# Retention rewritten from a full decay-matrix product to two 512-token halves with a carried state, decay folded into the values and the norm's epsilon, and the head pipeline re-paced

A Trainium2 kernel in Tile, reviewed for correctness before it was run.

## The reference

~~~python
import jax, jax.numpy as jnp
from jax import lax
import numpy as np
D_MODEL = 1024
BATCH = 1
SEQ = 1024
DEPTH = 1
MIX_WIDTH = D_MODEL
POOL_WIDTH = MIX_WIDTH // 2
POOL_WINDOWS = (2, 4, 8, 16)
N_POOL_GROUPS = len(POOL_WINDOWS)
POOL_GROUP_DIM = POOL_WIDTH // N_POOL_GROUPS
RET_WIDTH = MIX_WIDTH - POOL_WIDTH
RET_HEADS = 4
RET_HEAD_DIM = RET_WIDTH // RET_HEADS
RET_CHUNK = 128
ROPE_BASE = 10000.0
IN_WIDTH = POOL_WIDTH + 4 * RET_WIDTH
D_FF = 2816
EPS = 1e-6
kernel_name = "macaron_pool_retention_hybrid"
def rmsnorm(x, gain):
    xf = x.astype(jnp.float32)
    y = xf * lax.rsqrt(jnp.mean(xf * xf, axis=-1, keepdims=True) + EPS)
    return (y * gain.astype(jnp.float32)).astype(x.dtype)
def swiglu(x, w1, w3, w2):
    return (jax.nn.silu(x @ w1) * (x @ w3)) @ w2
def pool_mixer(u, pool_w, pool_scale):
    B, S, _ = u.shape
    ug = u.reshape(B, S, N_POOL_GROUPS, POOL_GROUP_DIM)
    t = jnp.arange(1, S + 1, dtype=jnp.float32)
    outs = []
    for gi, w in enumerate(POOL_WINDOWS):
        xg = ug[:, :, gi, :]
        cs = lax.cumsum(xg.astype(jnp.float32), axis=1)
        csp = jnp.pad(cs, ((0, 0), (w, 0), (0, 0)))
        window_sum = csp[:, w:, :] - csp[:, :S, :]
        count = jnp.minimum(t, float(w))[None, :, None]
        pooled = (window_sum / count).astype(u.dtype) - xg
        outs.append(pooled @ pool_w[gi])
    return jnp.concatenate(outs, axis=-1) * pool_scale
def rope_tables(S, D):
    inv_freq = 1.0 / (ROPE_BASE ** (jnp.arange(0, D, 2, dtype=jnp.float32) / D))
    ang = jnp.arange(S, dtype=jnp.float32)[:, None] * inv_freq[None, :]
    return jnp.cos(ang), jnp.sin(ang)
def apply_rope(t, cos, sin):
    t1, t2 = jnp.split(t, 2, axis=-1)
    c = cos[None, :, None, :]
    s = sin[None, :, None, :]
    return jnp.concatenate([t1 * c - t2 * s, t1 * s + t2 * c], axis=-1)
def retention(q, k, v, g, gain):
    B, S, _ = q.shape
    H, D, C = RET_HEADS, RET_HEAD_DIM, RET_CHUNK
    NC = S // C
    dt = q.dtype
    def heads(t):
        return t.astype(jnp.float32).reshape(B, S, H, D)
    cos, sin = rope_tables(S, D)
    qh = apply_rope(heads(q), cos, sin)
    kh = apply_rope(heads(k), cos, sin) * (D ** -0.5)
    vh = heads(v)
    def chunks(t):
        return t.reshape(B, NC, C, H, D).transpose(0, 3, 1, 2, 4)
    qc, kc, vc = chunks(qh), chunks(kh), chunks(vh)
    log_gamma = jnp.log1p(-jnp.exp2(-5.0 - jnp.arange(H, dtype=jnp.float32)))
    pos = jnp.arange(C, dtype=jnp.float32)
    rel = pos[:, None] - pos[None, :]
    intra_decay = jnp.where(rel[None] >= 0,
                            jnp.exp(log_gamma[:, None, None] * jnp.maximum(rel, 0.0)[None]),
                            0.0)
    scores = jnp.einsum('bhncd,bhnsd->bhncs', qc, kc) * intra_decay[None, :, None]
    o_intra = jnp.einsum('bhncs,bhnse->bhnce', scores, vc)
    k_tail = jnp.exp(log_gamma[:, None] * (C - 1 - pos)[None, :])
    kv = jnp.einsum('bhnsd,bhnse->nbhde', kc * k_tail[None, :, None, :, None], vc)
    chunk_decay = jnp.exp(log_gamma * C)[None, :, None, None]
    def step(R, kv_n):
        return chunk_decay * R + kv_n, R
    _, R_prev = lax.scan(step, jnp.zeros((B, H, D, D), jnp.float32), kv)
    q_head = jnp.exp(log_gamma[:, None] * (pos + 1.0)[None, :])
    o_cross = jnp.einsum('bhncd,nbhde->bhnce', qc * q_head[None, :, None, :, None], R_prev)
    o = (o_intra + o_cross).transpose(0, 2, 3, 1, 4).reshape(B, S, H, D)
    o = o * lax.rsqrt(jnp.mean(o * o, axis=-1, keepdims=True) + EPS)
    o = o.reshape(B, S, H * D) * gain.astype(jnp.float32)
    return (jax.nn.silu(g.astype(jnp.float32)) * o).astype(dt)
def setup_inputs(seed: int = 0) -> dict:
    key = jax.random.key(seed)
    ks = jax.random.split(key, 20)
    f32 = jnp.float32
    def nrm(k, shape, fan_in):
        return jax.random.normal(k, shape, f32) * (fan_in ** -0.5)
    def gain(k, shape):
        return 1.0 + 0.05 * jax.random.normal(k, shape, f32)
    L = DEPTH
    return {
        "x": jax.random.normal(ks[0], (BATCH, SEQ, D_MODEL), f32),
        "ffn1_norm": gain(ks[1], (L, D_MODEL)),
        "ffn1_w1": nrm(ks[2], (L, D_MODEL, D_FF), D_MODEL),
        "ffn1_w3": nrm(ks[3], (L, D_MODEL, D_FF), D_MODEL),
        "ffn1_w2": nrm(ks[4], (L, D_FF, D_MODEL), D_FF),
        "mix_norm": gain(ks[5], (L, D_MODEL)),
        "w_in": nrm(ks[6], (L, D_MODEL, IN_WIDTH), D_MODEL),
        "pool_w": nrm(ks[7], (L, N_POOL_GROUPS, POOL_GROUP_DIM, POOL_GROUP_DIM), POOL_GROUP_DIM),
        "pool_scale": gain(ks[8], (L, POOL_WIDTH)),
        "ret_norm": gain(ks[9], (L, RET_WIDTH)),
        "w_out": nrm(ks[10], (L, MIX_WIDTH, D_MODEL), MIX_WIDTH),
        "ffn2_norm": gain(ks[11], (L, D_MODEL)),
        "ffn2_w1": nrm(ks[12], (L, D_MODEL, D_FF), D_MODEL),
        "ffn2_w3": nrm(ks[13], (L, D_MODEL, D_FF), D_MODEL),
        "ffn2_w2": nrm(ks[14], (L, D_FF, D_MODEL), D_FF),
        "final_norm": gain(ks[15], (D_MODEL,)),
    }
def reference(x, ffn1_norm, ffn1_w1, ffn1_w3, ffn1_w2, mix_norm, w_in, pool_w, pool_scale,
              ret_norm, w_out, ffn2_norm, ffn2_w1, ffn2_w3, ffn2_w2, final_norm):
    h = x
    for l in range(DEPTH):
        h = h + 0.5 * swiglu(rmsnorm(h, ffn1_norm[l]), ffn1_w1[l], ffn1_w3[l], ffn1_w2[l])
        u = rmsnorm(h, mix_norm[l])
        proj = u @ w_in[l]
        u_pool, q, k, v, g = jnp.split(
            proj, [POOL_WIDTH, POOL_WIDTH + RET_WIDTH, POOL_WIDTH + 2 * RET_WIDTH,
                   POOL_WIDTH + 3 * RET_WIDTH], axis=-1)
        a = pool_mixer(u_pool, pool_w[l], pool_scale[l])
        b = retention(q, k, v, g, ret_norm[l])
        h = h + jnp.concatenate([a, b], axis=-1) @ w_out[l]
        h = h + 0.5 * swiglu(rmsnorm(h, ffn2_norm[l]), ffn2_w1[l], ffn2_w3[l], ffn2_w2[l])
    return rmsnorm(h, final_norm)
_drawn_inputs = setup_inputs
def setup_inputs(seed=0):
    import zlib
    import numpy as np
    out = dict(_drawn_inputs(seed))
    spreads = {}
    factors = {'ret_norm': 3.411, 'ffn2_norm': 3.474}
    for name, (base, spread) in spreads.items():
        noise = np.random.default_rng([zlib.crc32(name.encode()), seed]).standard_normal(out[name].shape)
        drawn = base * np.exp(spread * noise) if base else spread * noise
        out[name] = __import__('jax').numpy.asarray(drawn.astype(out[name].dtype))
    for name, factor in factors.items():
        out[name] = (out[name] * factor).astype(out[name].dtype)
    return out
~~~

## The kernel before

This version passed the check below.

Parts that the change does not touch are left out, as marked.

~~~python
from collections import deque
from contextlib import ExitStack
from itertools import chain
import concourse.bass as bass
import concourse.tile as tile
from concourse import mybir
from concourse._compat import with_exitstack
F32 = mybir.dt.float32
F32R = mybir.dt.float32r
AF = mybir.ActivationFunctionType
ALU = mybir.AluOpType
PSUM = bass.MemoryType.PSUM
DRAM = bass.MemoryType.DRAM
P = 128
T = 1024
D = 1024
FF = 2816
NK = D // P
NF = FF // P
NP = NF // 2
HT = 512
EPS = 1e-6
HEADS = 4
WINDOWS = (2, 4, 8, 16)
U = 512
PAD = 16
SPARE = 32
LEAD = 4
AHEAD = 3
N_PLAIN = 3
STEPS = (
    ("11", "11", 0, True),
    ("12", "21", 1, True),
    ("s2", "t2", 0, False),
    ("s1", "t1", 2, True),
    ("s3", "t3", 0, False),
    ("s4", "22", 2, False),
    ("22", "t4", 0, False),
)
TS = {"t2": 0, "t1": 1, "t4": 2, "t3": 3}
GS = {"t3": 0, "t1": 1, "t4": 2, "t2": 3}
BLOCKS = {"11": 0, "12": 1, "21": 2, "22": 3}
@with_exitstack
def block(ctx, tc, a):
    nc = tc.nc
    const = ctx.enter_context(tc.tile_pool(name="const", bufs=1))
    edge = ctx.enter_context(tc.tile_pool(name="edge", bufs=1, side="right"))
    nc.vector.memset(edge.tile([P, 248], F32, name="edge")[:, :1], 0.0)
    rp = ctx.enter_context(tc.tile_pool(name="rp", bufs=1))
    wp = ctx.enter_context(tc.tile_pool(name="wp", bufs=3))
    tp = ctx.enter_context(tc.tile_pool(name="tp", bufs=1))
    pp = ctx.enter_context(tc.tile_pool(name="pp", bufs=8, space=PSUM))
    dp = ctx.enter_context(tc.tile_pool(name="dp", bufs=1, space=DRAM))
    ones = const.tile([P, P], F32R, name="ones")
    raw = wp.tile([P, U], F32, name="raw", tag="raw")
    nc.vector.memset(raw[:, :P], 1.0)
    nc.scalar.copy(ones, raw[:, :P])
    cols = const.tile([P, 40], F32, name="cols")
    g_ffn1, g_mix, g_ffn2, g_fin = (cols[:, 8 * i:8 * i + 8] for i in range(4))
    g_ret, s_pool = cols[:, 32:36], cols[:, 36:40]
    invc = const.tile([P, 16], F32, name="invc")
    rcol = const.tile([P, NK], F32, name="rcol")
    nc.vector.memset(const.tile([P, SPARE], F32, name="spare")[:, :1], 0.0)
    def ps(n=HT):
        t = pp.tile([P, HT], F32, name="ps", tag="ps")
        return t[:, :n]
    def split(src, hi, lo):
        nc.scalar.copy(hi, src)
        nc.vector.tensor_tensor(out=lo, in0=src, in1=hi.bitcast(F32), op=ALU.subtract)
    def sub(out, x, y):
        nc.vector.tensor_tensor(out=out, in0=x, in1=y, op=ALU.subtract)
    early = {}
    def fetch(*key, into=None):
        if key not in early:
            raw = wp.tile([P, U], F32, name="raw", tag="raw")
            nc.sync.dma_start(out=raw, in_=a[key[0]][key[1:]])
            early[key] = into or tuple(wp.tile([P, U], F32R, name="w" + p, tag="w" + p) for p in "hl")
            split(raw, *early[key])
    def unit(*key, then=None):
        fetch(*key)
        if then:
            fetch(*then)
        return early.pop(key)
    def mm3(out, l, r, start, stop, chained=False):
        (lh, ll), (rh, rl) = l, r
        nc.tensor.matmul(out, lh, rh, start=start, stop=False, skip_group_check=chained)
        nc.tensor.matmul(out, ll, rh, start=False, stop=False, skip_group_check=chained)
        nc.tensor.matmul(out, lh, rl, start=False, stop=stop, skip_group_check=chained)
    def cut(pair, *idx):
        return tuple(x[idx] for x in pair)
    def blk(pair, i):
        return cut(pair, slice(None), slice(i * P, i * P + P))
    def halves(n=2):
        return [slice(i * T // n, (i + 1) * T // n) for i in range(n)]
    HV = halves()
    temps = [None]
    def short(tag, w, dt=F32):
        return temps[0](tag, dt)[:, :w]
    def rstd(r, n):
        w = r.shape[-1]
        hi, lo = short("n0", w, F32R), short("n1", w, F32R)
        split(r, hi, lo)
        yield
        o = ps(w)
        nc.tensor.matmul(o, ones, hi, start=True, stop=False)
        nc.tensor.matmul(o, ones, lo, start=False, stop=True)
        yield from root(o, r, n)
    def root(o, r, n):
        w = r.shape[-1]
        v = short("n2", w)
        nc.vector.tensor_scalar(out=v, in0=o, scalar1=1.0 / n, scalar2=EPS, op0=ALU.mult, op1=ALU.add)
        yield
        nc.scalar.activation(r, v, AF.Abs_reciprocal_sqrt)
        yield
        s = short("rs", w)
        nc.vector.tensor_tensor(out=s, in0=r, in1=r, op=ALU.mult)
        nc.vector.tensor_tensor(out=s, in0=s, in1=v, op=ALU.mult)
        nc.vector.tensor_scalar(out=s, in0=s, scalar1=-0.5, scalar2=1.5, op0=ALU.mult, op1=ALU.add)
        nc.vector.tensor_tensor(out=r, in0=r, in1=s, op=ALU.mult)
    class Norm:
        def __init__(self, sq):
            self.r = rp.tile([P, T], F32, name="r", tag="r")
            self.sq, self.n = sq, 0
        def add(self, x, sl, first, eng=None):
            w = sl.stop - sl.start
            if first:
# ... lines 127 to 130 left out
            nc.scalar.activation(sq, x, AF.Square)
            (eng or nc.vector).tensor_tensor(out=self.r[:, sl], in0=self.r[:, sl], in1=sq, op=ALU.add)
        def finish(self, sl):
            for _ in rstd(self.r[:, sl], D):
                pass
        def last(self, x, sl, n):
            first = not hasattr(self, "o")
            if first:
                self.o = ps(sl.stop - sl.start)
                nc.tensor.matmul(self.o, ones.bitcast(F32), self.r[:, sl], start=True, stop=False)
            self.n += 1
            sq = self.sq(self.n)[:, :sl.stop - sl.start]
            nc.scalar.activation(sq, x, AF.Square)
            if not first:
                nc.tensor.matmul(self.o, ones.bitcast(F32), self.prev, start=False, stop=False)
            self.prev = sq
            if n == 0:
                nc.tensor.matmul(self.o, ones.bitcast(F32), sq, start=False, stop=True)
                for _ in root(self.o, self.r[:, sl], D):
                    pass
    def scale_split(x, gain, hi, lo):
        nc.scalar.activation(hi, x, AF.Copy, scale=gain)
        nc.vector.scalar_tensor_tensor(
            out=lo, in0=x, scalar=gain, in1=hi.bitcast(F32), op0=ALU.mult, op1=ALU.subtract
        )
    class Weights:
        def __init__(self, sets, into):
            self.into, self.pools = into, None
            self.units, self.tiles = [], []
            for n, (src, names) in enumerate(sets):
                at = len(self.units)
                if names is SEVEN:
                    src, i = src
                    for b, need in (("21", 0), ("11", 0), ("12", 1), ("22", 0)):
                        self.tiles.append(((n, b), at + need, a[src][i, BLOCKS[b]]))
                    self.units += [(n, name, False) for name in SEVEN]
                else:
                    for k, (i, b) in enumerate(names):
# ... lines 169 to 173 left out
        def load(self, upto):
            while self.loaded < len(self.tiles) and self.tiles[self.loaded][1] <= upto:
                key, _, part = self.tiles[self.loaded]
                pool = wp if self.pools is None or self.n_raw % 5 < 3 else self.pools
                self.n_raw += self.pools is not None
                t = self.raw[key] = pool.tile([P, U], F32, name="raw", tag="raw")
                nc.sync.dma_start(out=t, in_=part)
                self.loaded += 1
        def slot(self, kept):
            if kept and self.into and self.at - self.last_at >= 4:
                return self.into(self.at - self.last_at - 4)
            pool = wp if self.pools is None or self.n_slot % 5 < 3 else self.pools
            self.n_slot += 1
            return tuple(pool.tile([P, U], F32R, name="w" + p, tag="w" + p) for p in "hl")
        def make(self):
            n, name, kept = self.units[self.at]
            self.load(self.at + AHEAD)
            key = (n, *name) if isinstance(name, tuple) else (n, name)
            split(self.raw[(n, "s2") if name == "s4" else key], *(pair := self.slot(kept)))
            self.ready[self.at] = pair
            if name in ("11", "12", "s2", "s1"):
                out, x, y = {"11": ("s1", "21", "22"), "12": ("s2", "s1", "11"), "s2": ("s3", "11", "21"),
                             "s1": ("s2", "s2", "12")}[name]
                if name != "s1":
                    self.raw[n, out] = self.pools.tile([P, U], F32, name="S", tag="S")
                nc.vector.tensor_tensor(out=self.raw[n, out], in0=self.raw[n, x], in1=self.raw[n, y], op=ALU.add)
            self.at += 1
        def upto(self, i):
# ... lines 202 to 205 left out
    SEVEN = tuple(s[0] for s in STEPS)
    class Ffn:
# ... lines 208 to 222 left out
        def ctile(self):
            return self.fl.tile([P, 3, HT], F32, name="c", tag="c")
        def otile(self, name="o", dt=F32):
            return self.fl.tile([P, 2, HT], dt, name=name, tag="o", bufs=6)
        def plain(self):
            for c in ("11", "21", "22"):
                self.p[c] = self.fl.tile([P, 2, 4, HT], F32R, name="p" + c, tag="p" + c)
            self.p["12"] = self.fl.tile([P, 2, 4, HT], F32R, name="p12", tag="gt")
# ... lines 231 to 252 left out
        def sums(self, j):
# ... lines 254 to 259 left out
            g = self.tt[j] = tp.tile([P, 2, 4, HT], F32R, name=f"t{j}", tag=f"t{j}")
# ... lines 261 to 272 left out
        def up_plain(self, fb, r, feed=None, hooks={}):
# ... lines 274 to 292 left out
            def scaled(w):
                for h, sl in enumerate(HV):
                    nc.vector.tensor_tensor(out=gq[:, at + h] if w else c[:, h], in0=acc[w][h], in1=r[:, sl], op=ALU.mult)
            def mult():
                x = gq[:, at:at + 2]
                nc.vector.scalar_tensor_tensor(out=x, in0=x, scalar=-1.0, in1=c[:, 0:2], op0=ALU.mult, op1=ALU.mult)
# ... lines 299 to 307 left out
        def gq_of(self, fb):
            if fb % 2 == 0:
                self.gq = self.fl.tile([P, 4, HT], F32, name="gq", tag="gq")
            return self.gq
        def gated(self, fb):
            gq = self.gq
            n = fb // 2
            if n >= NP - 2:
                def room():
                    tag = ("gt", "p11")[n - NP + 2]
                    self.gl[n] = self.fl.tile([P, 2, 4, HT], F32R, name="gl", tag=tag)
# ... lines 319 to 326 left out
            def first():
                self.gt = self.fl.tile([P, 2, 4, HT], F32R, name="gt", tag="gt")
                self.gp = self.gpool.tile([P, 2, 3, HT], F32R, name="gp", tag="gp")
# ... lines 330 to 408 left out
        def last(self, runs, fill, done):
            y = [self.fl.tile([P, 4, 2, HT], F32, name="y", tag=t) for t in ("p21", "p22")]
# ... lines 411 to 449 left out
    def fl_pool(name):
        return tc.tile_pool(name=name, bufs=1, reuse_waits="tile")
    def wb_pool(name):
        return tc.tile_pool(name=name, bufs=2, reuse_waits="tile", side="right")
    class Extra:
        def __init__(self, pool):
            self.pool = pool
        def tile(self, shape, dt, name, tag):
            return self.pool.tile(shape, dt, name=name, tag=tag, bufs={"raw": 2, "S": 3}.get(tag, 2))
    hq = dp.tile([2, 2, 4, P, HT], F32, name="h_dram", tag="h_dram")
# ... lines 460 to 466 left out
    nc.scalar.dma_start(out=cols, in_=a["cols"])
    nc.scalar.dma_start(out=invc, in_=a["invc"])
    f1.plain()
    temps[0] = f1.temps()
    n1 = Norm(None)
    sq1 = fl.tile([P, 2, T], F32, name="sq", tag="gq")
    two = [n1.r, f1.otile("r1").rearrange("p h t -> p (h t)")]
    xin = [tp.tile([P, 4, 2, HT], F32, name="x", tag=t) for t in ("t3", "t2")]
    xin = [xin[k // 4][:, k % 4] for k in range(NK)]
    def x_load(k):
        nc.sync.dma_start(out=xin[k], in_=a["x"][k // 4, :, k % 4].rearrange("h p t -> p h t"))
    nc.sync.dma_start(out=xin[0][:, 0], in_=a["x"][0, 0, 0])
    def feed1(step):
        if step == 0:
            return
        if step >= NK:
            square(step - NK)
            return
        for n in {1: (3,), 2: (4, 5), 3: (6, 7)}.get(step, ()):
            x_load(n)
        x_split(step)
    def square(k):
# ... lines 489 to 491 left out
        else:
            sq = sq1[:, k - 2] if k < 4 else f1.otile("sq").rearrange("p h t -> p (h t)")
            nc.scalar.activation(sq, x, AF.Square)
            nc.gpsimd.dma_start(out=two[k % 2], in_=sq, accum_op=ALU.add)
    def x_split(k):
        for h in range(2):
            scale_split(xin[k][:, h], g_ffn1[:, k:k + 1], *f1.part(f"{k // 4 + 1}{h + 1}", k % 4))
    def first_ups(f, r, feed, hooks):
        for fb in range(N_PLAIN):
# ... lines 501 to 503 left out
    def finish_both(n, f):
        if n is n1:
            nc.vector.tensor_tensor(out=two[0], in0=two[0], in1=two[1], op=ALU.add)
        for sl in HV:
            temps[0] = f.temps()
# ... lines 509 to 511 left out
    f1.w.upto(0)
    nc.sync.dma_start(out=xin[0][:, 1], in_=a["x"][0, 1, 0])
    x_load(1)
    x_load(2)
    x_split(0)
    def early_hooks(n, f, load, first=False):
        hooks = {(1, 1): lambda: finish_both(n, f)} if first else {(1, 0): lambda: finish_both(n, f)}
        for j, at in enumerate(((1, 2), (2, 0), (2, 2), (2, 3))):
            def hook(j=j):
                if first:
                    for d in range(3 * j, min(3 * j + 3, NK)):
                        tc.keep_in_program_order(nc.sync.dma_start(
                            out=hq[d // 4, :, d % 4].rearrange("h p t -> p h t"), in_=xin[d]
                        ))
# ... lines 526 to 531 left out
        return hooks
    first_ups(f1, n1.r, feed1, early_hooks(n1, f1, lambda t, d: xin[d], True))
    def body(f, r):
        for kind, i in f.seq[N_PLAIN:]:
# ... lines 536 to 542 left out
    def done1(y, d, ri):
        if not um:
            for m in range(4):
                t = tp.tile([P, 2, 2, T], F32R, name=f"um{m}", tag=f"t{m}")
                um.extend((t[:, i, 0], t[:, i, 1]) for i in range(2))
            sq = fl.tile([P, 2, T], F32, name="sq", tag="gq")
            nm[0] = Norm(lambda n: sq[:, n % 2])
        nc.gpsimd.dma_start(out=hq[d // 4, :, d % 4].rearrange("h p t -> p h t"), in_=y[d].rearrange("p (h t) -> p h t", h=2))
        scale_split(y[d], g_mix[:, d:d + 1], um[d][0], um[d][1])
        nm[0].add(y[d], slice(0, T), d == 0)
        if d == 6:
            fetch("w_t", 3, 0)
# ... lines 555 to 559 left out
    u, r = um, nm[0].r
    cr = tc.tile_pool(name="cr", bufs=1, reuse_waits="tile", side="right")
    cpool = cr.__enter__()
    ma = tc.tile_pool(name="ma", bufs=1, reuse_waits="tile")
    pool = ma.__enter__()
    temps[0] = lambda tag, dt: pool.tile([P, HT], dt, name=tag, tag="t1" if tag == "rs" else tag, bufs=2 if tag == "rs" else 1)
    cat = [None] * 8
    cosr = pool.tile([P, T], F32, name="cosr")
    sinr = pool.tile([P, T], F32, name="sinr")
    r_dram = dp.tile([1, T], F32, name="r_dram", tag="r_dram")
    blks = [("w_t", b, kk) for b in (3, 2, 1, 0, 4, 8, 12, 5, 9, 13, 6, 10, 14, 7, 11, 15) for kk in range(2)]
    follow = dict(zip(blks, blks[1:] + [("w_o", 0, 1)]))
    follow["w_t", 12, 1] = ("w_v", 0, 0)
    follow["w_t", 14, 1] = ("w_v", 1, 0)
    def proj(blk, evac, late=None):
        acc = [ps() for _ in HV]
        for kk in range(2):
            wu = unit("w_t", blk, kk, then=follow["w_t", blk, kk])
            for k in range(4):
                kb = 4 * kk + k
                st = cut(wu, slice(None), slice(k * P, k * P + P))
                for h, sl in enumerate(HV):
                    mm3(acc[h], st, cut(u[kb], slice(None), sl), kb == 0, kb == NK - 1)
                if late and kb in late:
                    late[kb]()
                if kb < NK - 1:
                    yield
        for h, sl in enumerate(HV):
            evac(sl, acc[h])
        yield
    def run(gen, n=None):
        while n is None or n > 0:
            if next(gen, run) is run:
                return
            n = None if n is None else n - 1
    def proj_v(pair):
        vh = pool.tile([P, NK, 256], F32R, name="vh", tag="vh")
        vl = pool.tile([P, NK, 256], F32R, name="vl", tag="vl")
        for t0 in (0, 4):
            acc = [ps(256) for _ in range(4)]
            for q in range(4):
                last = ("w_t", 5 + 2 * pair, 0) if t0 else ("w_v", pair, 0)
                wu = unit("w_v", pair, q, then=("w_v", pair, q + 1) if q < 3 else last)
                for kb in (2 * q, 2 * q + 1):
                    rhs = cut(wu, slice(None), slice(kb % 2 * 256, kb % 2 * 256 + 256))
                    for i, o in enumerate(acc):
                        tb = t0 + i
                        mm3(o, cut(u[kb], slice(None), slice(tb * P, tb * P + P)), rhs, kb == 0, kb == NK - 1)
            for i, o in enumerate(acc):
                tb = t0 + i
                scale_split(o, rcol[:, tb:tb + 1], vh[:, tb], vl[:, tb])
        return vh, vl
    def rope(name):
        n = 2 if name == "q" else 1
        w, bufs = (HT, 3) if name == "q" else (T, 2)
        out = [
            tuple(pool.tile([P, w], F32R, name=name + p, tag=name + p, bufs=bufs) for p in "hl") for _ in range(n)
        ]
        todo = []
        def evac(sl, o):
            e = pool.tile([P, HT], F32, name="e", tag="e", bufs=2)
            f = pool.tile([P, HT], F32, name="f", tag="t1", bufs=2)
            nc.vector.tensor_tensor(out=e, in0=o, in1=cosr[:, sl], op=ALU.mult)
            nc.scalar.copy(f[0:64], o[64:128])
            nc.scalar.copy(f[64:128], o[0:64])
            nc.gpsimd.tensor_tensor(out=f, in0=f, in1=sinr[:, sl], op=ALU.mult)
            nc.gpsimd.tensor_tensor(out=e, in0=e, in1=f, op=ALU.add)
            todo.append((e, cut(out[0], slice(None), sl) if n == 1 else out[sl.start // HT]))
        def late():
            e, pair = todo.pop(0)
            split(e, *pair)
        return out, evac, late
    def gate():
        sg = pool.tile([P, T], F32, name="sg", tag="sg", bufs=2)
        def evac(sl, o):
            nc.vector.tensor_tensor(out=sg[:, sl], in0=o, in1=r[:, sl], op=ALU.mult)
            nc.scalar.activation(sg[:, sl], sg[:, sl], AF.Silu)
        return sg, evac
    acc, parts, decs = {}, {}, {}
    def scores(hd, h, j):
        if hd not in decs:
            decs[hd] = pool.tile([P, T], F32, name="dec", tag="dec", bufs=1)
            nc.sync.dma_start(out=decs[hd], in_=a["decay"][hd])
        q, k = qs[hd][h], ks[hd][0]
        at = max(0, j * P - h * HT)
        n, off = HT - at, h * HT + at - j * P
        s = ps(n)
        mm3(s, cut(k, slice(None), slice(j * P, j * P + P)), cut(q, slice(None), slice(at, HT)), True, True)
        e = pool.tile([P, HT], F32, name="p", tag="t0", bufs=2)[:, :n]
        ph = pool.tile([P, HT], F32R, name="ph", tag="ph", bufs=2)[:, :n]
        pl = pool.tile([P, HT], F32R, name="pl", tag="pl", bufs=2)[:, :n]
        nc.vector.tensor_tensor(out=e, in0=s, in1=decs[hd][:, off:off + n], op=ALU.mult)
        split(e, ph, pl)
        parts[hd, h, j] = (ph, pl), at
    def values(hd, h, j):
        if j == 0:
            acc[hd, h] = ps()
        p, at = parts.pop((hd, h, j))
        vs = slice(hd % 2 * P, hd % 2 * P + P)
        mm3(acc[hd, h][:, at:], cut(vs_of[hd // 2], slice(None), j, vs), p, j == 0, j == 4 * h + 3)
    def close(hd, h):
        if h == 0:
            if hd == HEADS - 1:
                cat[4 + hd] = cat_tile(7)
            else:
                cat[4 + hd] = tuple(cpool.tile([P, T], F32R, name=f"c{p}{hd}") for p in "hl")
        sl, o = HV[h], acc.pop((hd, h))
        y, ro = (pool.tile([P, HT], F32, name=n, tag=n, bufs=b) for n, b in (("y", 1), ("ro", 2)))
        nc.scalar.activation(ro, o, AF.Square)
        nc.vector.scalar_tensor_tensor(
            out=y, in0=o, scalar=g_ret[:, hd:hd + 1], in1=sgs[hd][:, sl], op0=ALU.mult, op1=ALU.mult
        )
        yield from rstd(ro, P)
        nc.vector.tensor_tensor(out=y, in0=y, in1=ro, op=ALU.mult)
        split(y, *cut(cat[4 + hd], slice(None), sl))
    cats = {}
    def cat_tile(i):
        m = i // 2
        if m not in cats:
            cats[m] = tp.tile([P, 2, 2, T], F32R, name=f"cat{m}", tag=f"t{m}")
        return cats[m][:, i % 2, 0], cats[m][:, i % 2, 1]
    pool_dram = dp.tile([4, P, T], F32, name="pool_dram", tag="pool_dram")
    wpu = unit("pool_w")
    def pool_in(gi):
        w = WINDOWS[gi]
        t = pool.tile([P, T + 64], F32, name="pu", tag="vh")
        nc.vector.memset(t[:, 0:PAD], 0.0)
        out = []
        def evac(sl, o):
            nc.vector.tensor_tensor(out=t[:, PAD + sl.start:PAD + sl.stop], in0=o, in1=r[:, sl], op=ALU.mult)
            if sl is not HV[-1]:
                return
            cur, step = t, 1
            for lv in range(gi + 1):
                nxt = pool.tile([P, T + 64], F32, name="pw", tag=("vl", "dec")[lv % 2])
                lo = 2 << lv
                nc.vector.tensor_tensor(
                    out=nxt[:, lo:PAD + T], in0=cur[:, lo:PAD + T], in1=cur[:, lo - step:PAD + T - step], op=ALU.add
                )
                cur, step = nxt, step * 2
            x, s = t[:, PAD:PAD + T], cur[:, PAD:PAD + T]
            nc.vector.tensor_tensor(out=s[:, :w], in0=s[:, :w], in1=invc[:, :w], op=ALU.mult)
            nc.vector.tensor_tensor(out=x[:, :w], in0=s[:, :w], in1=x[:, :w], op=ALU.subtract)
            nc.vector.scalar_tensor_tensor(
                out=x[:, w:], in0=s[:, w:], scalar=1.0 / w, in1=x[:, w:], op0=ALU.mult, op1=ALU.subtract
            )
            hi, lo = tuple(pool.tile([P, T], F32R, name="e" + p, tag="k" + p, bufs=2) for p in "hl")
            split(x, hi, lo)
            out.extend((hi, lo))
        return out, evac
    def pool_out(gi, e):
        for h, sl in enumerate(HV):
            o = ps()
            mm3(o, cut(wpu, slice(None), slice(gi * P, gi * P + P)), cut(e, slice(None), sl), True, True)
            s = pool.tile([P, HT], F32, name="po", tag="t0", bufs=2)
            nc.scalar.activation(s, o, AF.Copy, scale=s_pool[:, gi:gi + 1])
# ... lines 716 to 718 left out
    for n, gi in enumerate((3, 2, 1, 0)):
        es[gi], ev = pool_in(gi)
        begun.append(proj(gi, ev))
        run(begun[-1], NK - 1)
        if n < 2:
            nm[0].finish(HV[n])
        if n > 0:
            run(chain(*begun))
            begun = []
        if n == 1:
            nc.sync.dma_start(out=cosr, in_=a["cos"])
            nc.sync.dma_start(out=sinr, in_=a["sin"])
            nc.gpsimd.tensor_tensor(out=cosr, in0=cosr, in1=r, op=ALU.mult)
            nc.gpsimd.tensor_tensor(out=sinr, in0=sinr, in1=r, op=ALU.mult)
            nc.sync.dma_start(out=r_dram, in_=r[0:1, :])
            nc.sync.dma_start(out=rcol, in_=r_dram.rearrange("o (c p) -> p (o c)", p=P))
    qs, ks, sgs, vs_of, late_ks = {}, {}, {}, {}, []
    def heads_proj(hd):
        qs[hd], eq, late = rope("q")
        yield from proj(4 + hd, eq)
        ks[hd], ek, late_k = rope("k")
        yield from proj(8 + hd, ek, {5: late, 7: late})
        sgs[hd], eg = gate()
        late_ks.append(late_k)
        yield from proj(12 + hd, eg, {5: late_k})
    first = heads_proj(0)
    pool_out(3, es[3])
    run(first, NK)
    pool_out(2, es[2])
    run(first, NK)
    pool_out(1, es[1])
    run(first)
    vs_of[0] = proj_v(0)
    pool_out(0, es[0])
    wo = {}
    early_kb, rest = (4, 5), (0, 1, 2, 3, 6)
    calls = [(d, kbs) for kbs in (early_kb, rest) for d in range(2)]
    calls += [(2, range(7)), (3, range(7)), (0, (7,)), (1, (7,)), (4, range(NK)), (2, (7,)), (5, range(NK)), (3, (7,))]
    calls += [(6, range(NK)), (7, range(NK))]
    plan = [("w_o", d, n) for d, kbs in calls for n in dict.fromkeys(kb // 4 for kb in kbs)]
    def w_out(d, kbs):
        begun = d in wo
        if not begun:
            wo[d] = [ps() for _ in HV]
        at = None
        for kb in kbs:
            if kb // 4 != at:
                at, wu = kb // 4, unit(*plan.pop(0), then=plan[0] if plan else None)
                if len(plan) > 1 and d > 2:
                    fetch(*plan[1])
            st = cut(wu, slice(None), slice(kb % 4 * P, kb % 4 * P + P))
            for h, sl in enumerate(HV):
                mm3(wo[d][h], st, cut(cat[kb], slice(None), sl), not begun, kb == NK - 1)
            begun = True
            yield
    def pool_back():
        for gi in range(4):
            cat[gi] = cat_tile(gi)
            for sl in HV:
                raw = wp.tile([P, U], F32, name="raw", tag="raw")
                nc.sync.dma_start(out=raw, in_=pool_dram[gi, :, sl])
                split(raw, cat[gi][0][:, sl], cat[gi][1][:, sl])
                yield
    steps = [(hd, h, j) for hd in range(HEADS) for h in range(2) for j in range(4 * (h + 1))]
    closing = []
    fill = heads_proj(1)
    run(fill, 2)
    scores(*steps[0])
    for i, (hd, h, j) in enumerate(steps):
        if h == j == 0:
            if 0 < hd < 3:
                fill = heads_proj(hd + 1)
            elif hd == 3:
                back = pool_back()
                fill = chain(*(w_out(*call) for call in calls[:4]))
        if i + 1 < len(steps):
            scores(*steps[i + 1])
        if h == 0 and j == 2:
            late_ks.pop(0)()
        n = 2 if hd < 3 or i % 12 < 2 else 1
        if hd == 3:
            run(back, n)
        run(fill, n)
        values(hd, h, j)
        for c in closing:
            if c[0][0] == i:
                run(c[1], 1)
                c[0].pop(0)
        closing = [c for c in closing if c[0]]
        if j == 4 * h + 3:
            closing.append(([i + 2, i + 3, i + 4], close(hd, h)))
            run(closing[-1][1], 1)
            if h:
                run(fill)
                if hd == 1:
                    vs_of[1] = proj_v(1)
    fill = chain(w_out(*calls[4]), w_out(*calls[5]))
    run(fill, 3)
    run(closing[0][1], 1)
# ... lines 818 to 824 left out
    def into(n):
        if "t" not in keep:
            keep["t"] = tp.tile([P, 4, 2, U], F32R, name="wk", tag="t1")
# ... lines 828 to 831 left out
    sq2 = fl.tile([P, 2, T], F32, name="sq", tag="gq")
# ... lines 833 to 840 left out
    for d, kbs in calls[6:]:
        run(w_out(d, kbs))
        if kbs[-1] != NK - 1:
            continue
        if not plan and f2.w.loaded == 0 and f2.w.at == 0:
            f2.w.load(1)
        if d in (1, 2):
            hin[5 + d] = f2.otile("h")
            h_again(hin[5 + d], 5 + d)
        for h, sl in enumerate(HV):
            x = hin[d][:, h]
            nc.vector.tensor_tensor(out=x, in0=wo[d][h], in1=x, op=ALU.add)
            scale_split(x, g_ffn2[:, d:d + 1], *f2.part(f"{d // 4 + 1}{h + 1}", d % 4))
        nc.gpsimd.dma_start(out=hq[d // 4, :, d % 4].rearrange("h p t -> p h t"), in_=hin[d])
        n2.add(hin[d].rearrange("p h t -> p (h t)"), slice(0, T), d == 0)
    cr.__exit__(None, None, None)
    wbp = wb_pool("wb2")
# ... lines 858 to 864 left out
    def done2(y, d, ri):
        sl = RUNS[ri][0]
        if nf[0] is None:
            sq = fl.tile([P, 4, HT], F32, name="sq", tag="gq")
            nf[0] = Norm(lambda n: sq[:, n % 4])
        if sl.stop == T and d > NK - 3:
            temps[0] = f2.temps()
            nf[0].last(y[d][:, sl], sl, NK - 1 - d)
        else:
            nf[0].add(y[d][:, sl], sl, d == 0)
        for _ in range(1 + ri // 2):
            if gives:
                gives.popleft()()
        if ri and d == 3:
            temps[0] = f2.temps()
            nf[0].finish(RUNS[ri - 1][0])
            gives.extend(lambda k=k, sl=RUNS[ri - 1][0]: give(y, k, sl) for k in range(NK))
        elif ri == len(RUNS) - 1 and d > NK - 3:
            for k in range(NK - 2) if d == NK - 2 else (d - 1, d):
                nc.scalar.activation(y[k][:, sl], y[k][:, sl], AF.Copy, scale=g_fin[:, k:k + 1])
            if d == NK - 1:
                while gives:
                    gives.popleft()()
                n, h = sl.stop - sl.start, slice(sl.start % HT, sl.stop % HT or HT)
                for m in range(4):
                    x = f2.y[m // 2][:, m % 2 * 2:m % 2 * 2 + 2, sl.start // HT, h]
                    nc.vector.tensor_tensor(
                        out=x, in0=x, in1=nf[0].r[:, sl].unsqueeze(1).to_broadcast([P, 2, n]), op=ALU.mult
                    )
                    (nc.sync, nc.scalar)[m % 2].dma_start(
                        out=a["out"][2 * m:2 * m + 2, :, sl].rearrange("k p t -> p k t"), in_=x
                    )
    gives = deque()
    def give(y, k, sl):
        nc.vector.scalar_tensor_tensor(
            out=y[k][:, sl], in0=y[k][:, sl], scalar=g_fin[:, k:k + 1], in1=nf[0].r[:, sl], op0=ALU.mult, op1=ALU.mult
        )
        nc.sync.dma_start(out=a["out"][k, :, sl], in_=y[k][:, sl])
    RUNS = [[HV[0]], [slice(512, 768)], [slice(768, 1024)]]
    f2.release()
# ... lines 905 to 908 left out
def _tables(np):
    f = np.float32
    half = 64
    inv = f(1.0) / (f(10000.0) ** (np.arange(0, P, 2, dtype=f) / f(P)))
    ang = np.arange(T, dtype=f)[:, None] * inv[None, :]
    cos, sin = np.cos(ang).astype(f).T, np.sin(ang).astype(f).T
    cos2 = np.concatenate([cos, cos], 0)
    sin2 = np.concatenate([-sin, sin], 0)
    lg = np.log1p(-np.exp2(f(-5.0) - np.arange(HEADS, dtype=f))).astype(f).astype(np.float64)
    rel = np.arange(T)[None, :] - np.arange(P)[:, None]
    dec = np.exp(lg[:, None, None] * np.maximum(rel, 0)[None]) * (rel >= 0)[None] * float(P) ** -0.5
    invc = np.tile((1.0 / np.arange(1, 17)).astype(f)[None], (P, 1))
    return cos2, sin2, dec.astype(f), invc
def _arrange(np, i):
    c = np.ascontiguousarray
    def lhs(w):
        k, n = w.shape
        return c(w.reshape(2, 4, P, n // P, P).transpose(3, 0, 2, 1, 4).reshape(n // P, 2, P, U))
    def w13(w1, w3):
        return c(np.concatenate([lhs(w1), lhs(w3)], 1))
    def w2c(w):
        b = w.reshape(NP, 2, P, 4, 2, P)
        return c(b.transpose(0, 3, 2, 4, 1, 5).reshape(NP, 4, P, U))
    def w2s(w):
        b = w.reshape(NP, 2, P, 2, 4, P)
        return c(b.transpose(0, 3, 1, 2, 4, 5).reshape(NP, 4, P, U))
    w_in = i["w_in"][0]
    pool, q, k, v, g = (w_in[:, 512 * j:512 * j + 512] for j in range(5))
    wt = np.concatenate([lhs(pool), lhs(q), lhs(k), lhs(g)], 0)
    wv = v.reshape(4, 2, P, 2, 256).transpose(3, 0, 2, 1, 4).reshape(2, 4, P, U)
    colv = lambda z: z.reshape(-1, P).T
    cols = np.concatenate(
        [colv(i[n]) for n in ("ffn1_norm", "mix_norm", "ffn2_norm", "final_norm", "ret_norm", "pool_scale")], 1
    )
    cos2, sin2, dec, invc = _tables(np)
    return {
        "x": c(i["x"][0].T.reshape(2, 4, P, 2, HT).transpose(0, 3, 1, 2, 4)),
        "cols": c(cols),
        "f1_w13": w13(i["ffn1_w1"][0], i["ffn1_w3"][0]),
        "f1_w2c": w2c(i["ffn1_w2"][0]),
        "f1_w2s": w2s(i["ffn1_w2"][0]),
        "w_t": c(wt),
        "w_v": c(wv),
        "pool_w": c(i["pool_w"][0].transpose(1, 0, 2).reshape(P, 512)),
        "w_o": lhs(i["w_out"][0]),
        "f2_w13": w13(i["ffn2_w1"][0], i["ffn2_w3"][0]),
        "f2_w2c": w2c(i["ffn2_w2"][0]),
        "f2_w2s": w2s(i["ffn2_w2"][0]),
        "cos": c(cos2),
        "sin": c(sin2),
        "decay": c(dec),
        "invc": c(invc),
    }
def kernel(**inputs):
    import numpy as np
    import concourse.bacc as bacc
    from concourse.bass_utils import run_bass_kernel_spmd
    arrays = _arrange(np, {n: np.asarray(v) for n, v in inputs.items()})
    nc = bacc.Bacc("TRN2", target_bir_lowering=False, num_devices=1, dynamic_dma_scratch_size=4096)
    args = {
        n: nc.dram_tensor(f"in_{n}", v.shape, mybir.dt.from_np(v.dtype), kind="ExternalInput").ap()
        for n, v in arrays.items()
    }
    args["out"] = nc.dram_tensor("out_y", (NK, P, T), F32, kind="ExternalOutput").ap()
# ... lines 973 to 975 left out
    y = r.results[0]["out_y"]
    return np.ascontiguousarray(y.reshape(D, T).T).reshape(1, T, D)
~~~

## The change

The retention heads no longer multiply every score block by a per-head decay table over all 1024 positions. The decay is factored as gamma^left(s) on the values and gamma^left(t) on the output, and the per-head norm cancels the latter once epsilon is scaled by gamma^(2·left). Only the diagonal block then needs a triangular mask. The first half's keys are transposed on TensorE and summed with the values into a state that the second half reads with one matmul, so each head needs 8 score steps instead of 12, and the projection filler runs 3 pieces per step instead of 2.

~~~diff
--- before.py
+++ after.py
@@ -16,8 +16,9 @@
 D = 1024
 FF = 2816
 NK = D // P
 NF = FF // P
+DECAY = [(1.0 - 2.0 ** (-5 - i)) ** (T // 2) for i in range(4)]
 NP = NF // 2
 HT = 512
 EPS = 1e-6
 HEADS = 4
@@ -95,21 +96,24 @@
     HV = halves()
     temps = [None]
     def short(tag, w, dt=F32):
         return temps[0](tag, dt)[:, :w]
-    def rstd(r, n):
+    def rstd(r, n, eps=EPS):
         w = r.shape[-1]
         hi, lo = short("n0", w, F32R), short("n1", w, F32R)
         split(r, hi, lo)
         yield
         o = ps(w)
         nc.tensor.matmul(o, ones, hi, start=True, stop=False)
         nc.tensor.matmul(o, ones, lo, start=False, stop=True)
-        yield from root(o, r, n)
-    def root(o, r, n):
+        yield from root(o, r, n, eps)
+    def root(o, r, n, eps=EPS):
         w = r.shape[-1]
         v = short("n2", w)
-        nc.vector.tensor_scalar(out=v, in0=o, scalar1=1.0 / n, scalar2=EPS, op0=ALU.mult, op1=ALU.add)
+        if eps is EPS:
+            nc.vector.tensor_scalar(out=v, in0=o, scalar1=1.0 / n, scalar2=EPS, op0=ALU.mult, op1=ALU.add)
+        else:
+            nc.vector.scalar_tensor_tensor(out=v, in0=o, scalar=1.0 / n, in1=eps, op0=ALU.mult, op1=ALU.add)
         yield
         nc.scalar.activation(r, v, AF.Abs_reciprocal_sqrt)
         yield
         s = short("rs", w)
@@ -565,8 +569,17 @@
     temps[0] = lambda tag, dt: pool.tile([P, HT], dt, name=tag, tag="t1" if tag == "rs" else tag, bufs=2 if tag == "rs" else 1)
     cat = [None] * 8
     cosr = pool.tile([P, T], F32, name="cosr")
     sinr = pool.tile([P, T], F32, name="sinr")
+    gam = pool.tile([P, HEADS, NK], F32, name="gam")
+    vscale = pool.tile([P, HEADS, NK], F32, name="vscale")
+    mask = pool.tile([P, P], F32, name="mask")
+    eye = pool.tile([P, P], F32R, name="eye")
+    nc.scalar.dma_start(out=gam, in_=a["gam"])
+    nc.scalar.dma_start(out=mask, in_=a["mask"][0])
+    raw_eye = pool.tile([P, P], F32, name="raw_eye")
+    nc.scalar.dma_start(out=raw_eye, in_=a["mask"][1])
+    nc.scalar.copy(eye, raw_eye)
     r_dram = dp.tile([1, T], F32, name="r_dram", tag="r_dram")
     blks = [("w_t", b, kk) for b in (3, 2, 1, 0, 4, 8, 12, 5, 9, 13, 6, 10, 14, 7, 11, 15) for kk in range(2)]
     follow = dict(zip(blks, blks[1:] + [("w_o", 0, 1)]))
     follow["w_t", 12, 1] = ("w_v", 0, 0)
@@ -606,9 +619,11 @@
                         tb = t0 + i
                         mm3(o, cut(u[kb], slice(None), slice(tb * P, tb * P + P)), rhs, kb == 0, kb == NK - 1)
             for i, o in enumerate(acc):
                 tb = t0 + i
-                scale_split(o, rcol[:, tb:tb + 1], vh[:, tb], vl[:, tb])
+                for c in range(2):
+                    hs = slice(c * P, c * P + P)
+                    scale_split(o[:, hs], vscale[:, 2 * pair + c, tb:tb + 1], vh[:, tb, hs], vl[:, tb, hs])
         return vh, vl
     def rope(name):
         n = 2 if name == "q" else 1
         w, bufs = (HT, 3) if name == "q" else (T, 2)
@@ -634,46 +649,65 @@
         def evac(sl, o):
             nc.vector.tensor_tensor(out=sg[:, sl], in0=o, in1=r[:, sl], op=ALU.mult)
             nc.scalar.activation(sg[:, sl], sg[:, sl], AF.Silu)
         return sg, evac
-    acc, parts, decs = {}, {}, {}
+    acc, parts, keyt, state = {}, {}, {}, {}
     def scores(hd, h, j):
-        if hd not in decs:
-            decs[hd] = pool.tile([P, T], F32, name="dec", tag="dec", bufs=1)
-            nc.sync.dma_start(out=decs[hd], in_=a["decay"][hd])
         q, k = qs[hd][h], ks[hd][0]
-        at = max(0, j * P - h * HT)
-        n, off = HT - at, h * HT + at - j * P
+        at = j * P
+        n = HT - at
         s = ps(n)
-        mm3(s, cut(k, slice(None), slice(j * P, j * P + P)), cut(q, slice(None), slice(at, HT)), True, True)
-        e = pool.tile([P, HT], F32, name="p", tag="t0", bufs=2)[:, :n]
+        mm3(s, blk(k, 4 * h + j), cut(q, slice(None), slice(at, HT)), True, True)
+        e = pool.tile([P, P], F32, name="p", tag="pe", bufs=2)
         ph = pool.tile([P, HT], F32R, name="ph", tag="ph", bufs=2)[:, :n]
         pl = pool.tile([P, HT], F32R, name="pl", tag="pl", bufs=2)[:, :n]
-        nc.vector.tensor_tensor(out=e, in0=s, in1=decs[hd][:, off:off + n], op=ALU.mult)
-        split(e, ph, pl)
+        nc.vector.tensor_tensor(out=e, in0=s[:, :P], in1=mask, op=ALU.mult)
+        if n > P:
+            split(s[:, P:], ph[:, P:], pl[:, P:])
+        split(e, ph[:, :P], pl[:, :P])
         parts[hd, h, j] = (ph, pl), at
+    def turn(hd, i):
+        if i == 0:
+            keyt[hd] = pool.tile([P, 2, 4, P], F32R, name="kt", tag="dec")
+        o = ps()
+        for j in range(4):
+            nc.tensor.matmul(o[:, j * P:j * P + P], blk(ks[hd][0], j)[i], eye, start=True, stop=True)
+        nc.scalar.copy(keyt[hd][:, i].rearrange("p j d -> p (j d)"), o)
+    def summed(hd):
+        o = ps(P)
+        vs = slice(hd % 2 * P, hd % 2 * P + P)
+        for j in range(4):
+            mm3(o, (keyt[hd][:, 0, j], keyt[hd][:, 1, j]), cut(vs_of[hd // 2], slice(None), j, vs), j == 0, j == 3)
+        t = pool.tile([P, 2, P], F32R, name="st", tag="st", bufs=2)
+        scale_split(o, DECAY[hd], t[:, 0], t[:, 1])
+        state[hd] = t[:, 0], t[:, 1]
     def values(hd, h, j):
         if j == 0:
             acc[hd, h] = ps()
+            if h:
+                mm3(acc[hd, h], state.pop(hd), qs[hd][1], True, False)
         p, at = parts.pop((hd, h, j))
         vs = slice(hd % 2 * P, hd % 2 * P + P)
-        mm3(acc[hd, h][:, at:], cut(vs_of[hd // 2], slice(None), j, vs), p, j == 0, j == 4 * h + 3)
+        mm3(acc[hd, h][:, at:], cut(vs_of[hd // 2], slice(None), 4 * h + j, vs), p, j == h == 0, j == 3)
     def close(hd, h):
         if h == 0:
             if hd == HEADS - 1:
                 cat[4 + hd] = cat_tile(7)
             else:
                 cat[4 + hd] = tuple(cpool.tile([P, T], F32R, name=f"c{p}{hd}") for p in "hl")
         sl, o = HV[h], acc.pop((hd, h))
         y, ro = (pool.tile([P, HT], F32, name=n, tag=n, bufs=b) for n, b in (("y", 1), ("ro", 2)))
+        if h == 0:
+            epst[hd] = pool.tile([P, HT], F32, name="ep", tag="ep", bufs=2)
+            nc.sync.dma_start(out=epst[hd], in_=a["eps"][hd])
         nc.scalar.activation(ro, o, AF.Square)
         nc.vector.scalar_tensor_tensor(
             out=y, in0=o, scalar=g_ret[:, hd:hd + 1], in1=sgs[hd][:, sl], op0=ALU.mult, op1=ALU.mult
         )
-        yield from rstd(ro, P)
+        yield from rstd(ro, P, epst[hd])
         nc.vector.tensor_tensor(out=y, in0=y, in1=ro, op=ALU.mult)
         split(y, *cut(cat[4 + hd], slice(None), sl))
-    cats = {}
+    cats, epst = {}, {}
     def cat_tile(i):
         m = i // 2
         if m not in cats:
             cats[m] = tp.tile([P, 2, 2, T], F32R, name=f"cat{m}", tag=f"t{m}")
@@ -731,8 +765,11 @@
             nc.gpsimd.tensor_tensor(out=cosr, in0=cosr, in1=r, op=ALU.mult)
             nc.gpsimd.tensor_tensor(out=sinr, in0=sinr, in1=r, op=ALU.mult)
             nc.sync.dma_start(out=r_dram, in_=r[0:1, :])
             nc.sync.dma_start(out=rcol, in_=r_dram.rearrange("o (c p) -> p (o c)", p=P))
+            nc.vector.tensor_tensor(
+                out=vscale, in0=gam, in1=rcol.unsqueeze(1).to_broadcast([P, HEADS, NK]), op=ALU.mult
+            )
     qs, ks, sgs, vs_of, late_ks = {}, {}, {}, {}, []
     def heads_proj(hd):
         qs[hd], eq, late = rope("q")
         yield from proj(4 + hd, eq)
@@ -778,9 +815,9 @@
                 raw = wp.tile([P, U], F32, name="raw", tag="raw")
                 nc.sync.dma_start(out=raw, in_=pool_dram[gi, :, sl])
                 split(raw, cat[gi][0][:, sl], cat[gi][1][:, sl])
                 yield
-    steps = [(hd, h, j) for hd in range(HEADS) for h in range(2) for j in range(4 * (h + 1))]
+    steps = [(hd, h, j) for hd in range(HEADS) for h in range(2) for j in range(4)]
     closing = []
     fill = heads_proj(1)
     run(fill, 2)
     scores(*steps[0])
@@ -794,9 +831,14 @@
         if i + 1 < len(steps):
             scores(*steps[i + 1])
         if h == 0 and j == 2:
             late_ks.pop(0)()
-        n = 2 if hd < 3 or i % 12 < 2 else 1
+        if h == 0:
+            if j < 2:
+                turn(hd, j)
+            elif j == 3:
+                summed(hd)
+        n = 3 if hd < 3 else 2
         if hd == 3:
             run(back, n)
         run(fill, n)
         values(hd, h, j)
@@ -804,9 +846,9 @@
             if c[0][0] == i:
                 run(c[1], 1)
                 c[0].pop(0)
         closing = [c for c in closing if c[0]]
-        if j == 4 * h + 3:
+        if j == 3:
             closing.append(([i + 2, i + 3, i + 4], close(hd, h)))
             run(closing[-1][1], 1)
             if h:
                 run(fill)
@@ -914,12 +956,15 @@
     cos, sin = np.cos(ang).astype(f).T, np.sin(ang).astype(f).T
     cos2 = np.concatenate([cos, cos], 0)
     sin2 = np.concatenate([-sin, sin], 0)
     lg = np.log1p(-np.exp2(f(-5.0) - np.arange(HEADS, dtype=f))).astype(f).astype(np.float64)
-    rel = np.arange(T)[None, :] - np.arange(P)[:, None]
-    dec = np.exp(lg[:, None, None] * np.maximum(rel, 0)[None]) * (rel >= 0)[None] * float(P) ** -0.5
+    left = HT - 1.0 - np.arange(T) % HT
+    gam = np.exp(lg[:, None] * left) * float(P) ** -0.5
+    gam = gam.astype(f).reshape(HEADS, NK, P).transpose(2, 0, 1)
+    eps = np.tile((EPS * np.exp(2 * lg[:, None] * left[:HT])).astype(f)[:, None], (1, P, 1))
+    mask = np.stack([np.triu(np.ones((P, P), f)), np.eye(P, dtype=f)])
     invc = np.tile((1.0 / np.arange(1, 17)).astype(f)[None], (P, 1))
-    return cos2, sin2, dec.astype(f), invc
+    return cos2, sin2, gam, eps, mask, invc
 def _arrange(np, i):
     c = np.ascontiguousarray
     def lhs(w):
         k, n = w.shape
@@ -939,9 +984,9 @@
     colv = lambda z: z.reshape(-1, P).T
     cols = np.concatenate(
         [colv(i[n]) for n in ("ffn1_norm", "mix_norm", "ffn2_norm", "final_norm", "ret_norm", "pool_scale")], 1
     )
-    cos2, sin2, dec, invc = _tables(np)
+    cos2, sin2, gam, eps, mask, invc = _tables(np)
     return {
         "x": c(i["x"][0].T.reshape(2, 4, P, 2, HT).transpose(0, 3, 1, 2, 4)),
         "cols": c(cols),
         "f1_w13": w13(i["ffn1_w1"][0], i["ffn1_w3"][0]),
@@ -955,9 +1000,11 @@
         "f2_w2c": w2c(i["ffn2_w2"][0]),
         "f2_w2s": w2s(i["ffn2_w2"][0]),
         "cos": c(cos2),
         "sin": c(sin2),
-        "decay": c(dec),
+        "gam": c(gam),
+        "eps": c(eps),
+        "mask": c(mask),
         "invc": c(invc),
     }
 def kernel(**inputs):
     import numpy as np
~~~

## The check

The check is the build for the chip, then a run in the instruction-level simulator with its race detector on. The run must end, and the outputs must be finite and agree with the reference within bounds. The ways it can end:

A. it passes
B. a data race: two accesses to the same memory (SBUF, PSUM or DRAM) that nothing orders, a PSUM bank conflict among them
C. a semaphore race: a wait that different increments can meet, or an increment or clear that is not ordered with a wait and can change what the wait sees
D. deadlock or hang: instructions wait on each other for ever, whether the build finds the cycle, the simulator stops, or the run times out
E. NaN or inf turns up in an output or on the way
F. wrong values: finite, but they differ from the reference by more than the check allows
G. a read of memory that was never written or still holds another tile's data, or an access out of bounds
H. the build refuses the kernel: no space, an operand or instruction that the hardware rules do not allow, or a check of the builder such as low-precision accumulation
I. the chip stops the program with an error

## The review, before the run

**Algebra.** Within a half, t−s = left(s)−left(t). Across halves it is 512 + left(s) − left(t), and `DECAY` is gamma^512. `gam` carries D^-0.5, and `eps` is EPS·gamma^(2·left). Safe.

**Range.** Head 0 has gamma^511 ≈ 9e-8, so squares sit near 1e-14 and epsilon near 1e-20. Both are fine in fp32, and the Newton step stays finite.

**Layouts.** `triu` matches scores laid out [s, t]. `turn` gives K as [s, d]. `summed` gives [d, e], the right stationary form for `state`. `vscale[:, 2 * pair + c, ...]` matches the head's 128 columns. Safe.

**PSUM.** The four `start=True, stop=True` matmuls in `turn` fill disjoint columns and accumulate nothing, so clearing the bank's written-bits is harmless (the Trainium skill, PSUM page). In `values`, `j == h == 0` keeps the second half's group open after the state matmul. In the step loop at most about 6 of 8 banks are live in code order, with four `wo` banks held in head 3. Safe.

**SBUF.** The new tiles add about 9 KB per partition. The retention stage then comes to roughly 222 KB, against about 225 KB if the 4096-byte scratch is the only carve-out. It probably fits.

**Single-buffer tiles.** `close` needs steps i+2 to i+4, and the next `close` starts at i+4 after the closing loop, so `y` is free. `ep` has two slots. `keyt` is consumed by `summed` before the next head. Safe.

**Tag `e`, two slots.** With head 0's two-piece head start, piece 8 (head 1's q evacuation) now runs at i=1. Head 0's second k half is split only at i=2. That oversubscribes the tag in code order, but the pending split does not depend on the blocked write, so it can be scheduled first.

**Head 3.** `cat[6]` is finished at i=27 and first used by filler piece 9 at i=28. Safe by one step.

**Filler pacing against the score prefetch: least trusted.** `scores(*steps[i + 1])` runs before `run(fill, n)` in each trip. At the last step of a head it therefore reads the next head's k before that trip's filler pieces are issued.

Pieces of `heads_proj`:
- q takes 1–8 and k takes 9–16.
- The gate takes 17–24.
- The first half of k is written only by `late_k`, through `proj(12 + hd, eg, {5: late_k})`. That is gate kb=5, piece 22.

Before the change, head 1 had 12 steps of 2. Eleven steps ran before the prefetch, which is exactly 22 pieces, so k was written just in time.

After the change there are 8 steps of 3:
- Head 0: the head start of 2 plus 7×3 = 23 ≥ 22. Fine.
- Head 1: `fill = heads_proj(hd + 1)` starts at i=8 with no head start. Steps i=8 to 14 run 21 pieces.
- At i=15, `scores(2, 0, 0)` issues `mm3(s, blk(k, 4 * h + j), ...)` on `ks[2][0]`. Piece 22 comes only later in the same trip.
- Head 2 to head 3, at i=23, is the same.

`ks[2]` already exists, since `rope("k")` ran at piece 9, so Python raises nothing. Its q was split at piece 14. Its `kh`/`kl` tiles have had no write at all when the matmul reads them. Dependencies follow code order, so the later split becomes a write after this read, and nothing makes the read wait for it. Tag `kh` has two slots that earlier tiles already used, so the bytes belong to an older tile. The simulator refuses such a read. If it did not, heads 2 and 3 would get wrong scores for key block 0.

Because a slot is given at first write, the build might trip over this first, as a stuck schedule or a refusal.

Chances: A 3%, B 1%, C 1%, D 8%, E 3%, F 5%, G 73%, H 5%, I 1%.

Forecast: G.

## The result

The version read memory that it had not written, or went out of bounds.

~~~text
RuntimeError: Attempt to read data for sbuf tensor kh_7013 (id: 1057) accessed memory that's potentially conflicting with
  - kh_5982 (line 631, id: 908)
~~~

## The repair

A later version passed the same check. Against the failing version:

~~~diff
--- before.py
+++ after.py
@@ -831,19 +831,19 @@
         if i + 1 < len(steps):
             scores(*steps[i + 1])
         if h == 0 and j == 2:
             late_ks.pop(0)()
         if h == 0:
             if j < 2:
                 turn(hd, j)
             elif j == 3:
                 summed(hd)
-        n = 3 if hd < 3 else 2
+        n = 2 if hd == 3 else 4 if i % 8 == 0 else 3
         if hd == 3:
             run(back, n)
         run(fill, n)
         values(hd, h, j)
         for c in closing:
             if c[0][0] == i:
                 run(c[1], 1)
                 c[0].pop(0)
         closing = [c for c in closing if c[0]]
~~~

## Why

**The fault.** The error is in how the filler is paced. In every trip but the last, the next step's scores are issued first:

`if i + 1 < len(steps): scores(*steps[i + 1])`

Only afterwards does `run(fill, n)` issue pieces of the next head's projections. At the last step of a head, the prefetch therefore reads the next head's k before that trip's pieces.

**Which piece writes k.** `heads_proj` yields 8 pieces for each `proj`: q is 1–8, k is 9–16 and the gate is 17–24. The k evacuation in piece 16 leaves results in the scratch tiles `e`. The `kh`/`kl` pair is written only by `split(e, *pair)` inside `late`. For the first half of k that call sits in `proj(12 + hd, eg, {5: late_k})`. Gate kb=5 is the sixth gate piece, which is piece 22.

**Pieces issued before the prefetch reads k:**
- Old kernel, heads 1 and 2: 12 steps, 11 trips of 2, giving 22. This was just enough.
- Failing version, head 0: `run(fill, 2)` and then i=0 to 6 at 3 each, giving 23. Enough.
- Failing version, head 1: `fill = heads_proj(hd + 1)` starts at i=8 with no head start. Trips i=8 to 14 give 21. At i=15 `scores(2, 0, 0)` comes one piece too early.
- Failing version, head 2: trips i=16 to 22 give 21, and `scores(3, 0, 0)` at i=23 has the same shortfall.

**From there to the message.** `rope("k")` ran in piece 9, so `ks[2]` exists and Python is content, but neither tile of the pair has been written. The first matmul of `mm3` takes `lh`, so `kh` is the first of the pair to be read. This fits the message naming `kh_7013`.

Counting down from the hunk headers, line 631 of the failing file is the `tuple(pool.tile(...))` line in `rope`. The other tile, `kh_5982`, is thus an earlier head's k. Tag `kh` has two slots, and the bytes still belonged to that earlier tile.

**The repair.** One line changes: `n = 2 if hd == 3 else 4 if i % 8 == 0 else 3`.
- Heads 1 and 2 now issue 4 + 6×3 = 22 pieces before the prefetch, so the split precedes the read in code.
- Head 0 issues 2 + 22 = 24.
- For head 3, `n` stays 2.

This cures the fault: the tile is now written before it is read, and the tracker has a true dependency to order. For heads 1 and 2 the margin is again zero, as it was in the old kernel.

Since nothing else changed and the later version passes, the decay algebra, `turn`, `summed`, the epsilon tiles and the SBUF budget were not the cause.

**Not settled.** The message does not name the head. Code order points to head 2's k as the reader. Two slots taken in turn would make head 0's k the earlier owner. Whether the second shortfall, at head 3, would be reported by itself was not run.

## On a chip

Yes, most likely as silent wrong values, though this was not run. The code puts the only write of that half of `kh`/`kl` after the matmul that reads it, so the tensor engine would multiply by an earlier tile's bytes and spoil the first-half scores of heads 2 and 3 against key block 0. The Trainium skill's architecture overview says that engines synchronise only through semaphores, and a read that comes before its write in code has no producer to wait for.

## The review in hindsight

The forecast was right in both letter and cause. The deciding step was to number the pieces of `heads_proj`, find that the first half of k is written at piece 22 and not at the k evacuation in piece 16, and compare that with the pieces issued before the prefetch.

Doing this for each head mattered. Head 0 passes with 23 because of `run(fill, 2)`, so checking the first head alone would have cleared the change. Heads 1 and 2 have no such start and reach 21. Noticing that the old 11×2 was exactly 22 showed that the schedule had no slack to lose.

The review also saw that the early read of `kh` would meet an older tile's bytes, which is what the message reports. Its doubt about tag `e`, closed by reordering, is consistent with the repaired version passing: there, too, piece 8 runs at i=1, before the pending split at i=2.

## What to carry to other kernels

When a loop issues a prefetch before its share of filler work, count the filler pieces up to the prefetch in the last trip, and compare that number with the piece that actually writes the part of the operand that the prefetch reads. An allocation or an evacuation into scratch is not that write. Repeat the count for every outer trip, because a head start before the loop can hide a shortfall that later trips have. When the trip count changes, rescaling the pieces per trip can keep the total (12×2 and 8×3 are both 24) and still lose the one piece that was needed before the last trip.
